# A change to a kernel

A Trainium2 kernel in raw Bass. Each change is traced through the code before it is run; then its result is given, and at the end why.

## The inputs

From the reference program:

~~~python
D_MODEL = 2048
BATCH = 1
SEQ = 256
DEPTH = 2
GRID_W = 64
CTX_LEN = 256
Q_BLOCK = 128
RET_CHUNK = 128
ROPE_THETA = 10000.0
EPS = 1e-6
A_WIDTH = D_MODEL // 2
A_HEADS = 8
A_HEAD_DIM = A_WIDTH // A_HEADS // 2
A_V_DIM = 2 * A_HEAD_DIM
A_QK_WIDTH = 2 * A_HEADS * A_HEAD_DIM
B_WIDTH = D_MODEL - A_WIDTH
B_HEADS = 4
B_V_DIM = B_WIDTH // B_HEADS
B_K_DIM = B_V_DIM // 2
B_QK_WIDTH = B_HEADS * B_K_DIM
EV_SIZES = (A_QK_WIDTH, A_QK_WIDTH, A_WIDTH, A_WIDTH, B_QK_WIDTH, B_QK_WIDTH, B_WIDTH, B_WIDTH)
EV_IN = sum(EV_SIZES)
EV_MIX = A_WIDTH + B_WIDTH
C_HEADS = 16
C_KV_HEADS = 4
C_GROUP = C_HEADS // C_KV_HEADS
C_HEAD_DIM = D_MODEL // C_HEADS
C_WIDTH = C_HEADS * C_HEAD_DIM
C_KV_WIDTH = C_KV_HEADS * C_HEAD_DIM
OD_SIZES = (C_WIDTH, C_KV_WIDTH, C_KV_WIDTH, C_WIDTH)
OD_IN = sum(OD_SIZES)
N_EVEN = (DEPTH + 1) // 2
N_ODD = DEPTH // 2
kernel_name = 'hybrid_diffattn_retention_gqa_dit'
_drawn_inputs = setup_inputs
def setup_inputs(seed: int = 0) -> dict:
    key = jax.random.key(seed)
    ks = jax.random.split(key, 20)
    f32 = jnp.float32
    nrm = lambda k, shape, s: jax.random.normal(k, shape, f32) * s
    heads = jnp.arange(B_HEADS, dtype=f32)
    base_decay = jnp.log(-jnp.log1p(-(2.0 ** (-5.0 - heads))))
    return {
        'x': nrm(ks[0], (BATCH, SEQ, D_MODEL), 1.0),
        'c': nrm(ks[1], (BATCH, D_MODEL), 1.0),
        'ctx': nrm(ks[2], (BATCH, CTX_LEN, D_MODEL), 1.0),
        'c_ctx': nrm(ks[3], (D_MODEL,), 1.0),
        'norm_g': 1.0 + nrm(ks[4], (DEPTH, D_MODEL), 0.02),
        'w_mod': nrm(ks[5], (DEPTH, D_MODEL, 3 * D_MODEL), D_MODEL ** -0.5),
        'b_mod': nrm(ks[6], (DEPTH, 3 * D_MODEL), 0.02),
        'ev_w_in': nrm(ks[7], (N_EVEN, D_MODEL, EV_IN), D_MODEL ** -0.5),
        'ev_w_out': nrm(ks[8], (N_EVEN, EV_MIX, D_MODEL), EV_MIX ** -0.5),
        'diff_lambda': nrm(ks[9], (N_EVEN, 4, A_HEAD_DIM), 0.1),
        'diff_subln': 1.0 + nrm(ks[10], (N_EVEN, A_V_DIM), 0.02),
        'ret_decay': base_decay + nrm(ks[11], (N_EVEN, 2, B_HEADS), 0.05),
        'ret_gn': 1.0 + nrm(ks[12], (N_EVEN, B_HEADS, B_V_DIM), 0.02),
        'od_w_in': nrm(ks[13], (N_ODD, D_MODEL, OD_IN), D_MODEL ** -0.5),
        'od_w_out': nrm(ks[14], (N_ODD, C_WIDTH, D_MODEL), C_WIDTH ** -0.5),
        'qk_norm': 1.0 + nrm(ks[15], (N_ODD, 2, C_HEAD_DIM), 0.02),
        'final_norm': 1.0 + nrm(ks[16], (D_MODEL,), 0.02),
    }
def setup_inputs(seed=0):
    import zlib
    import numpy as np
    out = dict(_drawn_inputs(seed))
    spreads = {}
    factors = {'norm_g': 3.996,
     'diff_lambda': 8.0,
     'diff_subln': 8.0,
     'ret_gn': 8.0,
     'qk_norm': 8.0,
     'final_norm': 2.895}
    for name, (base, spread) in spreads.items():
        noise = np.random.default_rng([zlib.crc32(name.encode()), seed]).standard_normal(out[name].shape)
        drawn = base * np.exp(spread * noise) if base else spread * noise
        out[name] = __import__('jax').numpy.asarray(drawn.astype(out[name].dtype))
    for name, factor in factors.items():
        out[name] = (out[name] * factor).astype(out[name].dtype)
    return out
~~~

## The kernel

This version passes the check below. Parts that the changes do not touch are left out, as marked.

~~~python
import math
from contextlib import ExitStack
import numpy as np
import concourse.bass as bass
from concourse import mybir
F32 = mybir.dt.float32
F32R = mybir.dt.float32r
ALU = mybir.AluOpType
ACT = mybir.ActivationFunctionType
AX_X = mybir.AxisListType.X
P = 128
D_MODEL = 2048
SEQ = 256
CTX = 256
T = SEQ + CTX
# ... lines 16 to 18 left out
KT = D_MODEL // P
NCH = KT // 2
CH = 2 * 512
A_HEADS, A_DIM = 8, 64
B_HEADS, B_DIM = 4, 128
# ... lines 24 to 32 left out
N_B = N_A + NCH * A_HEADS
N_O0 = N_B + 2 * NCH * B_HEADS
# ... lines 35 to 40 stand in the diff
S_END = 201
(R_S, R_LG, R_LAM, R_EXP2, R_PROD, R_NEG, R_SUM, R_REC, R_C2, R_SUB, R_EPS, R_RMS) = (
    0, 32, 40, 41, 43, 45, 47, 49, 51, 52, 53, 54)
R_END = 62
M_SCALE0, M_SHIFT0, M_GATE0, M_SCALE1, M_SHIFT1, M_GATE1 = (16 * i for i in range(6))
# ... lines 46 to 61 left out
def out_blocks():
    for i in range(8):
        first = i < 4
        yield (i, i % 4, range(EARLY) if first else range(EARLY, KT),
               EARLY // 2 * i if first else 4 * (EARLY // 2) + (KT - EARLY) // 2 * (i - 4))
def bass_hybrid_backbone(nc, x_t, w_mod, w_all, small_in, mats_in, trig_in,
                         dist_in, out):
    ctx = ExitStack()
    with ctx:
        def sb(name, shape, dt=F32):
            return ctx.enter_context(nc.sbuf_tensor(name, shape, dt))
        def sem(name):
            return ctx.enter_context(nc.semaphore(name))
# ... lines 75 to 79 left out
        act_hi = sb("act_hi", [P, KT, T], F32R)
        act_lo = sb("act_lo", [P, KT, T], F32R)
        stream = sb("stream", [P, KT, T])
# ... lines 83 to 86 left out
        qk = sb("qk", [P, 2, T])
# ... lines 88 to 90 left out
        prob = sb("prob", [P, 3, 512])
        tmp_o_at = nc.sbuf_base
        tmp_o = sb("tmp_o", [P, 2, 512])
        tmp_r = sb("tmp_r", [P, 2, 512])
        small = sb("small", [P, S_END])
        stat = sb("stat", [P, R_END])
        modv = sb("modv", [P, 2, 96])
# ... lines 98 to 102 left out
        pj = ctx.enter_context(nc.psum_tensor("pj", [P, 4, 512], F32))
        sa = ctx.enter_context(nc.psum_tensor("sa", [P, 512], F32))
        sc = ctx.enter_context(nc.psum_tensor("sc", [P, 512], F32))
        tr = ctx.enter_context(nc.psum_tensor("tr", [P, 512], F32))
# ... lines 107 to 109 left out
        normed = [tmp_r[:, 0, :], tmp_r[:, 1, :], kv[:, 0, :], kv[:, 1, :]]
        modulated = [tmp_o[:, 0, :], tmp_o[:, 1, :], qk[:, 0, :], qk[:, 1, :]]
        depth = len(normed)
        def st(c, n=1):
            return stat[:, c:c + n]
# ... lines 115 to 123 left out
        w_hi_done, w_lo_done, w_used = sem("w_hi_done"), sem("w_lo_done"), sem("w_used")
# ... lines 125 to 128 left out
        ss_sq, ss_add, ss_sum, ss_root, ss_rec, ss_spread, ss_inv = (
            sem("ss_sq"), sem("ss_add"), sem("ss_sum"), sem("ss_root"), sem("ss_rec"), sem("ss_spread"), sem("ss_inv"))
        h_norm, h_lat, h_ctx = sem("h_norm"), sem("h_lat"), sem("h_ctx")
        act_hi_done, act_lo_done = sem("act_hi_done"), sem("act_lo_done")
        scale_ready = sem("scale_ready")
        proj_done = [sem(f"proj_done{i}") for i in range(4)]
        bank_free = [sem(f"bank_free{i}") for i in range(4)]
        x1_lat = sem("x1_lat")
# ... lines 137 to 141 left out
        a_t, a_pt, a_o, a_sq, a_ss, a_root, a_inv, a_spread, a_y, a_out = (
            sem("a_t"), sem("a_pt"), sem("a_o"), sem("a_sq"), sem("a_ss"), sem("a_root"), sem("a_inv"),
            sem("a_spread"), sem("a_y"), sem("a_out"))
# ... lines 145 to 147 left out
        b_s, b_pt, b_o, b_ocopy, b_mean, b_xc, b_sq, b_var, b_root, b_inv, b_spread, b_y, b_out = (
            sem("b_s"), sem("b_pt"), sem("b_o"), sem("b_ocopy"), sem("b_mean"), sem("b_xc"), sem("b_sq"),
            sem("b_var"), sem("b_root"), sem("b_inv"), sem("b_spread"), sem("b_y"), sem("b_out"))
        cq_sq, cq_ss, cq_root, cq_inv, cq_spread, cq_n, cq_rot, cq_sin, cq_cos, cq_rope = (
            sem("cq_sq"), sem("cq_ss"), sem("cq_root"), sem("cq_inv"), sem("cq_spread"),
            sem("cq_n"), sem("cq_rot"), sem("cq_sin"), sem("cq_cos"), sem("cq_rope"))
        ck_sq, ck_ss, ck_root, ck_inv, ck_spread, ck_n, ck_rot, ck_sin, ck_cos, ck_rope = (
            sem("ck_sq"), sem("ck_ss"), sem("ck_root"), sem("ck_inv"), sem("ck_spread"),
# ... lines 156 to 163 left out
        def past(eng, s, value):
            if not isinstance(value, int) or value > 0:
# ... lines 166 to 171 stand in the diff
        def evacs_b(b, blk, t):
            return 8 + 2 * b + blk if t < 3 else 8
        def evacs_o0(i, t):
            return 16 + i if t < 3 else 8 + i
        def evacs_c(j, blk, t):
            return 24 + 3 * j + blk if t < 2 else (24 if t == 2 else 16) + 2 * j + blk
        def evacs_o1(i, t):
            return 36 + i if t < 2 else (32 if t == 2 else 24) + i
        def done_c(j, blk, t):
            return {0: 24 + 3 * j + blk, 1: 24 + 2 * j + blk, 2: 16 + 2 * j + blk}[t]
        def done_out(layer, i, t):
            return ((16, 16, 8), (36, 32, 24))[layer][t] + i
        @block.sync
        def _(sp):
# ... lines 186 to 236 left out
            for i, fb, kts, n0 in out_blocks():
# ... lines 238 to 241 left out
                if i < 4:
# ... lines 243 to 245 left out
                    else:
                        sp.wait_ge(bank_free[3], evacs_o0(i, 3))
                    sp.dma_start(aux[:, 0:4, :], x_t[4 * fb:4 * fb + 4].rearrange("k p t -> p k t")) \
                        .then_inc(xr_loaded, 16)
            sp.wait_ge(a_rope, A_HEADS)
            sp.dma_start(trig[:, :, :], trig_in[1]).then_inc(trig_loaded, 16)
            def body_c(j, first=False):
# ... lines 253 to 259 stand in the diff
            body_c(0, True)
            with sp.Fori(1, C_KV) as j:
                body_c(j)
            with sp.Fori(0, 7) as i:
                for c in range(AHEAD, WSLOTS + AHEAD):
                    load_w(N_O1 + WSLOTS * i + c, c)
# ... lines 266 to 272 left out
        def _(pe):
# ... lines 274 to 298 left out
            def project(n0, kt, ntiles, ncols, free_count, act_base=None, kts=range(KT), slot0=0):
                c, k2 = (kt - kts[0]) // 2, kt % 2
                slot, width = (slot0 + c) % WSLOTS, P * ntiles
                if k2 == 0:
                    pe.wait_ge(w_lo_done, n0 + c + 1)
                if act_base is not None:
                    pe.wait_ge(act_lo_done, act_base + kt + 1)
                for t in range(ntiles):
                    if kt == kts[0]:
                        past(pe, bank_free[t], free_count(t))
                    cols = slice(k2 * width + P * t, k2 * width + P * t + P)
                    acc = pj[:, t, 0:ncols]
                    wh, wl = w_hi[:, slot, cols], w_lo[:, slot, cols]
                    mm(acc, wh, act_hi[:, kt, 0:ncols], start=(kt == kts[0]), stop=False)
                    mm(acc, wh, act_lo[:, kt, 0:ncols], start=False, stop=False)
                    last = mm(acc, wl, act_hi[:, kt, 0:ncols], start=False, stop=(kt == kts[-1]))
                    if kt == kts[-1] and t < ntiles - 1:
                        last.then_inc(proj_done[t], 1)
                if k2 == 1:
                    last.then_inc(w_used, 1)
# ... lines 319 to 322 left out
            def token_sums(dst, tiles):
                for i, parts in enumerate(tiles):
# ... lines 325 to 332 stand in the diff
            def sum_mod(it):
                pe.wait_ge(m_lat, 2 * NCH * (it + 1))
                pe.wait_ge(m_ctx, 2 * NCH * (it + 1))
                for v in range(2):
                    for f in range(4):
                        last = mm(sa[:, 4 * v + f:4 * v + f + 1], m_acc[:, v, P * f:P * f + P], ones[:, 0:1],
# ... lines 339 to 345 left out
            def attend_a(a, s):
# ... lines 347 to 394 left out
                if s == 14:
                    pe.wait_ge(a_sq, a + 1)
                    pe.wait_ge(a_exp, 8 * a + 8)
                    token_sums(sc, [[tmp_r[:, 0, P * i:P * i + P]] for i in range(4)]).then_inc(a_ss, 1)
# ... lines 399 to 405 stand in the diff
                for i in range(4 if q < 2 else 2):
                    last = tp(tr[:, P * i:P * i + P], prob[:, 2, P * i:P * i + P], ident)
                last.then_inc(a_t, 1)
            def retain_b(b, s):
                if s == 0:
                    if isinstance(b, int) and b == 0:
# ... lines 412 to 414 left out
                    pe.wait_ge(bank_free[0], 8 + 2 * b + 2)
                    pe.wait_ge(bank_free[1], 8 + 2 * b + 1)
# ... lines 417 to 456 left out
                if s == 12:
                    pe.wait_ge(b_ocopy, 2 * b + 2)
                    pe.wait_ge(b_pt, 3 * b + 3)
                    for e in range(2):
                        last = mm(sa[:, :], ones, tmp_o[:, e, :], start=(e == 0), stop=(e == 1))
                    last.then_inc(b_mean, 1)
                if s == 16:
                    pe.wait_ge(b_sq, 2 * b + 2)
                    token_sums(sc, [[tmp_r[:, e, P * i:P * i + P] for e in range(2)] for i in range(4)]) \
# ... lines 466 to 472 stand in the diff
                    past(pe, c_exp, 8 * j)
                    token_sums(sa, [[tmp_o[:, i // 4, P * (i % 4):P * (i % 4) + P]] for i in range(8)]) \
# ... lines 475 to 481 stand in the diff
                        mm(bank[:, :], rot_c, qk[:, i, :], start=True, stop=True).then_inc(cq_rot, 1)
            def attend_c(j, s):
# ... lines 484 to 486 left out
                if s == 1:
                    pe.wait_ge(ck_sq, j + 1)
                    pe.wait_ge(m_out, 13 + j)
                    token_sums(sa, [[tmp_o[:, 0, P * i:P * i + P]] for i in range(4)]).then_inc(ck_ss, 1)
                    past(pe, c_out, 4 * j)
                    for i in range(4):
                        last = tp(ov[:, P * i:P * i + P], kv[:, 1, P * i:P * i + P], ident)
# ... lines 494 to 500 stand in the diff
                if s >= 11 and (s - 11) % 2 == 0 and (s - 11) // 2 < 8:
                    u = (s - 11) // 2
                    pe.wait_ge(c_p, 8 * j + u + 1)
                    past(pe, c_pt, 8 * j + u)
                    for i in range(4):
                        last = tp(tr[:, P * i:P * i + P], prob[:, u % 2, P * i:P * i + P], ident)
# ... lines 507 to 520 left out
                if s >= 15 and (s - 15) % 4 == 0 and (s - 15) // 4 < 4:
# ... lines 522 to 524 left out
                        pe.wait_ge(c_vtok, j + 1)
                    past(pe, c_out, 4 * j + g)
# ... lines 527 to 536 stand in the diff
                else:
                    for kt in (2 * c, 2 * c + 1):
                        project(n - c, kt, 4, T, lambda t: 0, 0, slot0=n - c)
                for g in range(MOD0_GROUPS):
                    if n == turn_at[g]:
                        spread_rows(g)
# ... lines 543 to 552 stand in the diff
                    attend_a(a, kt)
            body_a(1, 0)
            with pe.Fori(2, A_HEADS) as h:
                body_a(h, h - 1)
            def body_b(b, first=False):
                for s in range(2 * KT):
                    blk, kt = s // KT, s % KT
# ... lines 560 to 568 left out
            for i, fb, kts, n0 in out_blocks():
                for kt in kts:
                    project(N_O0 + n0, kt, 4, T, lambda t: evacs_o0(i, t), KT if i in (0, 4) else None, kts, n0)
                    if i < 4:
                        retain_b(B_HEADS - 1, EARLY * i + kt)
                if i == 3:
# ... lines 575 to 589 stand in the diff
            body_c(0, True)
            body_c(1)
            with pe.Fori(2, C_KV) as j:
# ... lines 593 to 604 stand in the diff
            act.wait_ge(consts_loaded, 32)
            f(st(R_S, 32), sm(S_C, 32), ACT.Silu).then_inc(s_whole, 1)
            act.wait_ge(s_whole, 1)
            act.wait_ge(zeroed, 2)
            f(vector_parts[:, :, 0:2], st(R_S, 32).rearrange("p (k v) -> p k v", v=2), ACT.Copy).then_inc(s_ready, 1)
# ... lines 610 to 623 stand in the diff
                f(w_hi[:, c % WSLOTS, 0:width], w_raw[:, c % WSLOTS, 0:width], ACT.Copy).then_inc(w_hi_done, 1)
            def loads(n, c):
# ... lines 626 to 648 stand in the diff
                    f(v_tok[:, :, 0:P], ov[:, :].rearrange("p (i d) -> p i d", i=4), ACT.Copy).then_inc(a_vtok, 1)
                if s == 1:
                    act.wait_ge(a_rope, a + 1)
                    for i in range(2):
                        f(op_hi[:, i, :], qk[:, i, :], ACT.Copy).then_inc(a_hi, 1)
                if s in (6, 8, 10, 12):
# ... lines 655 to 657 left out
                    f(pt[:, q // 2, 0:n, P * (q % 2):P * (q % 2) + P],
                      tr[:, 0:P * n].rearrange("p (i d) -> p i d", i=n), ACT.Copy).then_inc(a_pt, 1)
# ... lines 660 to 749 left out
            def evac_a(h):
                act.wait_ge(proj_done[1], h + 1)
                past(act, a_s, 8 * h)
                f(qk[:, 1, :], pj[:, 1, :], ACT.Copy).then_inc(bank_free[1], 1)
                act.wait_ge(w_used, N_A + NCH * (h + 1))
                f(stream[:, bass.ds(h, 1), :], pj[:, 3:4, :], ACT.Silu).then_inc(bank_free[3], 1)
            for n in range(AHEAD):
                split_hi(n, n)
            for n, (kind, what, c) in enumerate(prologue()):
                split_hi(n + AHEAD, n + AHEAD)
                k = n - FIRST_SQUARE
                if 0 <= k < KT:
                    act.wait_ge(x_loaded[k // 4], 16)
# ... lines 763 to 775 stand in the diff
                for kt in range(KT):
                    if kt % 2 == 0:
# ... lines 778 to 784 left out
            def body_b(b, first=False):
                n0 = N_B + 2 * NCH * b
                for s in range(2 * KT):
# ... lines 788 to 797 left out
                    if s == 2 * KT - 1:
                        act.wait_ge(proj_done[1], 8 + 2 * b + 2)
                        f(stream[:, bass.ds(2 * b + 8, 1), :], pj[:, 1:2, :], ACT.Copy).then_inc(bank_free[1], 1)
                        act.wait_ge(w_used, n0 + 2 * NCH)
                        f(stream[:, bass.ds(2 * b + 9, 1), :], pj[:, 2:3, :], ACT.Copy).then_inc(bank_free[2], 1)
                    if not first:
# ... lines 804 to 806 left out
            body_b(0, True)
# ... lines 808 to 822 stand in the diff
                    act.wait_ge(*((a_out, k + 1) if k < A_HEADS else (b_out, k - A_HEADS + 1)))
                    act_split(i, k, stream[:, k, :])
                else:
                    act.wait_ge(c_out, k + 1)
                    act_split(i, k, stream[:, k, SEQ:T])
            for k in range(4):
                o_hi(1, k, N_O0 - NCH)
            for i, fb, kts, n0 in out_blocks():
                for kt in kts:
                    if kt % 2 == 0:
                        c = n0 + (kt - kts[0]) // 2 + AHEAD
                        split_hi(N_O0 + c, c)
                    if i == 0 and kt + 4 < EARLY:
                        o_hi(1, kt + 4, N_O0 - NCH)
                    if i == 3 and kt >= EARLY - 4:
# ... lines 838 to 858 stand in the diff
                            else:
                                act.wait_ge(w_used, n0 + NCH)
                            f(stream[:, bass.ds(4 * j + t, 1), SEQ:T], pj[:, t:t + 1, 0:SEQ], ACT.Copy) \
                                .then_inc(bank_free[t], 1)
                    if s == KT + 4:
                        for t in range(4):
                            act.wait_ge(bank_free[t], evacs_c(j, 0, t) + 1)
                        gates = stream[:, bass.ds(4 * j, 4), SEQ:T]
                        f(gates, gates, ACT.Silu).then_inc(c_gate, 1)
                    if s == 2 * KT - 1:
                        for t in (1, 3):
                            if t < 3:
                                act.wait_ge(proj_done[t], done_c(j, 1, t) + 1)
                            else:
                                act.wait_ge(w_used, n0 + 2 * NCH)
                            past(act, c_s, 8 * j)
                            f(qk[:, t // 2, SEQ * (t % 2):SEQ * (t % 2) + SEQ], pj[:, t, 0:SEQ], ACT.Copy) \
                                .then_inc(bank_free[t], 1)
                    if s == 3 * KT - 1:
                        act.wait_ge(w_used, n0 + 3 * NCH)
                        past(act, c_vt, j)
                        f(kv[:, 1, :], pj[:, 1, :], ACT.Copy).then_inc(bank_free[1], 1)
                    if not first:
# ... lines 882 to 884 left out
            body_c(1)
# ... lines 886 to 906 stand in the diff
            for k in range(KT):
# ... lines 908 to 920 stand in the diff
            def tt(out_, a, b, op):
                return ve.tensor_tensor(out_, a, b, op)
            ve.memset(st(R_EPS), EPS)
            ve.memset(prob[:, 1, :], 0.0).then_inc(zeroed, 1)
# ... lines 925 to 927 left out
            tt(st(R_PROD + 1, 1), sm(S_DL + 2), sm(S_DL + 3), ALU.mult).then_inc(setup_v, 1)
            ve.tensor_scalar(st(R_SUB), sm(S_SUBLN), 1.0 - LAMBDA_INIT, None, ALU.mult).then_inc(setup_v, 1)
            ve.wait_ge(zeroed, 1)
            def add_square(count, k, n):
                ve.wait_ge(ss_sq, count)
                past(ve, ss_add, count - 1)
                tt(prob[:, 1, 0:n], prob[:, 1, 0:n], tmp_r[:, k % 2, 0:n], ALU.add).then_inc(ss_add, 1)
            def mod0_out(g):
                col = (M_SCALE0, M_SHIFT0)[g % 2] + 4 * (g // 2)
# ... lines 937 to 941 left out
                if g % 2 == 1:
                    col = M_SCALE0 + 4 * (g // 2)
# ... lines 944 to 948 left out
            def copy_rows(g):
                ve.wait_ge(w_used, mod_end[g])
                past(ve, row_spread, g - 1)
                ve.tensor_copy(m_acc[0:4, g % 2, :], (tr, sa)[g % 2][0:4, :]).then_inc(row_copied, 1)
            def finish_scale(layer):
                c0 = M_SCALE1
                for v in range(2):
                    ve.scalar_tensor_tensor(modv[:, v, c0:c0 + 16], modv[:, v, c0:c0 + 16], 1.0,
                                            sm(S_G + 16 * layer, 16), ALU.add, ALU.mult).then_inc(scale_ready, 1)
                ve.wait_ge(scale_ready, 2 * PAIRS + 2)
            def split_lo(n, c, width=CH):
                ve.wait_ge(w_hi_done, n + 1)
                s = c % WSLOTS
# ... lines 962 to 984 stand in the diff
                if c == 0:
                    past(ve, m_sum, it)
                for k2 in range(2):
                    for v in range(vectors):
                        k = 2 * c + k2
                        src, coef, acc = m_raw[:, c % MSLOTS, 512 * k2:512 * k2 + 512], st(R_S + 2 * k + v), m_acc[:, v, :]
# ... lines 991 to 996 left out
            def mod_out(it, vectors=2):
                ve.wait_ge(m_sum, it + 1)
                for v in range(vectors):
                    last = ve.tensor_tensor(modv[:, v, bass.ds(4 * it + 4 * MOD0_GROUPS, 4)], sa[:, 4 * v:4 * v + 4],
# ... lines 1001 to 1006 left out
            def h_step(layer, k, first, last):
                if k == first:
# ... lines 1009 to 1015 stand in the diff
                        ve.wait_ge(a_hi, 2 * a + i + 1)
                        tt(op_lo[:, i, :], qk[:, i, :], op_hi[:, i, :].bitcast(F32), ALU.subtract) \
                            .then_inc(a_lo, 1)
                    if not (isinstance(a, int) and a == 0):
# ... lines 1020 to 1179 left out
            for n, (kind, what, c) in enumerate(prologue()):
# ... lines 1181 to 1194 left out
                if n in runs:
                    first, last = runs[n]
# ... lines 1197 to 1213 left out
            def body_b(b, first=False):
                n0 = N_B + 2 * NCH * b
                for s in range(2 * KT):
# ... lines 1217 to 1230 left out
                    if s == 2 * KT - 1:
                        ve.wait_ge(proj_done[0], 8 + 2 * b + 2)
                        ve.tensor_copy(kv[:, 1, :], pj[:, 0, :]).then_inc(bank_free[0], 1)
# ... lines 1234 to 1239 left out
            body_b(0, True)
            ve.wait_ge(dist_loaded, 16)
# ... lines 1242 to 1247 stand in the diff
                        ve.wait_ge(proj_done[t], done_out(layer, i, t) + 1)
                    else:
                        ve.wait_ge(w_used, (N_O0, N_O1)[layer] + block_end[i])
                    for v in range(n // 256):
                        cols = slice(256 * v, 256 * v + 256)
                        tile = stream[:, 4 * fb + t, cols]
                        old = aux[:, t, cols] if layer == 0 and i < 4 else tile
                        col = (M_GATE0, M_GATE1)[layer] + 4 * fb + t
                        ve.scalar_tensor_tensor(tile, pj[:, t, cols], modv[:, v, col:col + 1], old, ALU.mult,
# ... lines 1257 to 1263 stand in the diff
                ve.wait_ge(act_hi_done, n + 1)
                cols = slice(0, T) if i == 1 else slice(SEQ, T)
                width = T if i == 1 else SEQ
                tt(act_lo[:, k, 0:width], stream[:, k, cols], act_hi[:, k, 0:width].bitcast(F32), ALU.subtract) \
                    .then_inc(act_lo_done, 1)
            for k in range(4):
                o_lo(1, k)
            for i, fb, kts, n0 in out_blocks():
# ... lines 1272 to 1283 left out
                if i < 4:
                    ve.wait_ge(xr_loaded, 16 * (fb + 1))
                if i == 3:
                    ve.wait_ge(b_dc, B_HEADS)
                    ve.memset(prob[:, 1, :], 0.0).then_inc(zeroed, 1)
# ... lines 1289 to 1309 stand in the diff
                                .then_inc(bank_free[t], 1)
                    if s == 2 * KT - 1:
                        for t in (0, 2):
                            ve.wait_ge(proj_done[t], done_c(j, 1, t) + 1)
                            past(ve, c_s, 8 * j)
                            ve.tensor_copy(qk[:, t // 2, 0:SEQ], pj[:, t, 0:SEQ]).then_inc(bank_free[t], 1)
                    if s == 3 * KT - 1:
                        ve.wait_ge(proj_done[0], done_c(j, 2, 0) + 1)
                        ve.tensor_copy(kv[:, 0, :], pj[:, 0, :]).then_inc(bank_free[0], 1)
# ... lines 1319 to 1325 stand in the diff
            ve.tensor_scalar(sm(S_QK), sm(S_QK), C_DIM ** -0.5, None, ALU.mult).then_inc(setup_v, 1)
            ve.wait_ge(setup_v, 4)
            ve.wait_ge(trig_loaded, 32)
            body_c(0, True)
            body_c(1)
# ... lines 1331 to 1346 stand in the diff
                    ve.wait_ge(c_t, 8 * C_KV)
# ... lines 1348 to 1356 stand in the diff
                    .then_inc(out_ready, 1)
def _rotation(dim):
    axis, half = dim // 2, dim // 4
# ... lines 1360 to 1366 left out
def _angles(dim):
    axis, half = dim // 2, dim // 4
# ... lines 1369 to 1380 left out
def kernel(**inputs):
# ... lines 1382 to 1384 left out
    def chunks(w, blocks):
        cols = [np.concatenate([w[:, s:s + n] for s, n in b], 1) for b in blocks]
# ... lines 1387 to 1405 left out
    for n, (kind, what, c) in enumerate(prologue()):
        if kind == "mod":
            third = 1 - what % 2
            cols = 2048 * third + 512 * (what // 2)
# ... lines 1410 to 1419 left out
        for i, fb, kts, n0 in out_blocks():
# ... lines 1421 to 1450 left out
~~~

## The check

Each version is built for the chip and then run in the instruction-level simulator with its race detector on. The run must end, and the outputs must be finite and agree with the reference within bounds. A version can fail by a data race, a semaphore race, a deadlock, NaN or inf, wrong values, a read of memory that it has not written, or a refusal by the build. The simulator fills memory that was never written with NaN and refuses most reads of bytes that still belong to an earlier tile.

## Change 1, to the kernel above

~~~diff
--- before.py
+++ after.py
@@ -35,6 +35,9 @@
 N_C = N_O0 + NCH * 4
 N_O1 = N_C + 3 * NCH * C_KV
 N_END = N_O1 + NCH * 4
+LAT, CONTEXT = range(SEQ // P), range(SEQ // P, T // P)
+ADDED_LAT, ADDED_CTX = 2 * KT, 2 * KT + 4
+CTX_SUMS, CTX_SPREAD, CTX_INPUT = 4, 6, 12
 EARLY = 12
 S_C, S_G, S_B, S_SUBLN, S_DECAY, S_GN, S_QK, S_FN, S_DL = 0, 32, 64, 160, 161, 169, 177, 179, 195
 S_SEL = 199
@@ -166,6 +169,8 @@
                 eng.wait_ge(s, value)
         mod_end = {what: n + 1 for n, (kind, what, c) in enumerate(prologue()) if kind == "mod" and c == NCH - 1}
         runs = input_runs()
+        def normed_context(layer, k):
+            return 2 * KT * layer + k + 1
         turn_at = [mod_end[g] + (g < 3) for g in range(MOD0_GROUPS)]
         def evacs_a(h, t):
             return h
@@ -253,7 +258,7 @@
                 for c in range(3 * NCH):
                     load_w(N_C + 3 * NCH * j + c + AHEAD, c + AHEAD,
                            CH // 2 if 2 * NCH <= c + AHEAD < 3 * NCH else CH)
-                    if first and c >= NCH and c % 2 == 0:
+                    if first and NCH <= c and c % 2 == 0:
                         load_m_lat(12 + j, (c - NCH) // 2)
                     elif not first and c % 3 == 0:
                         load_m_lat(12 + j, c // 3)
@@ -325,8 +330,8 @@
                     for n, part in enumerate(parts):
                         last = mm(dst[:, i:i + 1], part, ones[:, 0:1], start=(n == 0), stop=(n == len(parts) - 1))
                 return last
-            def spread(banks, n):
-                for i in range(n):
+            def spread(banks, columns):
+                for i in columns:
                     last = tp(banks[i // 4][:, P * (i % 4):P * (i % 4) + P],
                               st(R_RMS + i).to_broadcast([P, P]), ident)
                 return last
@@ -399,7 +404,7 @@
                 if s == 15:
                     pe.wait_ge(a_inv, a + 1)
                     pe.wait_ge(a_pt, 4 * a + 4)
-                    spread([tr], 4).then_inc(a_spread, 1)
+                    spread([tr], range(4)).then_inc(a_spread, 1)
             def transposes_a(a, q):
                 pe.wait_ge(a_p, 4 * a + q + 1)
                 past(pe, a_pt, 4 * a + q)
@@ -466,7 +471,7 @@
                         .then_inc(b_var, 1)
                 if s == 18:
                     pe.wait_ge(b_inv, b + 1)
-                    spread([sc], 4).then_inc(b_spread, 1)
+                    spread([sc], range(4)).then_inc(b_spread, 1)
             def norm_q_c(j, s):
                 if s == 35:
                     pe.wait_ge(cq_sq, 2 * j + 2)
@@ -475,7 +480,9 @@
                         .then_inc(cq_ss, 1)
                 if s == 38:
                     pe.wait_ge(cq_inv, j + 1)
-                    spread([sa, sc], 8).then_inc(cq_spread, 1)
+                    if isinstance(j, int) and j == 0:
+                        pe.wait_ge(ss_inv, 3)
+                    spread([sa, sc], range(8)).then_inc(cq_spread, 1)
                 if s == 41:
                     pe.wait_ge(cq_n, 2 * j + 2)
                     for i, bank in enumerate((sa, sc)):
@@ -494,7 +501,7 @@
                     last.then_inc(c_vt, 1)
                 if s == 3:
                     pe.wait_ge(ck_inv, j + 1)
-                    spread([sa], 4).then_inc(ck_spread, 1)
+                    spread([sa], range(4)).then_inc(ck_spread, 1)
                 if s == 5:
                     pe.wait_ge(ck_n, j + 1)
                     mm(sc[:, 0:SEQ], rot_c, kv[:, 0, 0:SEQ], start=True, stop=True).then_inc(ck_rot, 1)
@@ -527,10 +534,12 @@
                     for i in range(4):
                         last = mm(ov[:, 0:SEQ], v_tok[:, i, 0:P], pt[:, g % 2, i, :], start=(i == 0), stop=(i == 3))
                     last.then_inc(c_o, 1)
-            def spread_inverse(i, n):
-                token_sums(sc, [[prob[:, 1, P * t:P * t + P]] for t in range(n // P)]).then_inc(ss_sum, 1)
+            def norm_sums(tiles):
+                token_sums(sc[:, tiles[0]:tiles[-1] + 1], [[prob[:, 1, P * t:P * t + P]] for t in tiles]) \
+                    .then_inc(ss_sum, 1)
+            def norm_spread(i, tiles):
                 pe.wait_ge(ss_rec, i + 1)
-                spread([sc], n // P).then_inc(ss_spread, 1)
+                spread([sc], tiles).then_inc(ss_spread, 1)
             for n, (kind, what, c) in enumerate(prologue()):
                 if kind == "mod":
                     mod_rows(what, c, n)
@@ -543,10 +552,9 @@
                 if n == FIRST_SQUARE + KT + 1:
                     pe.wait_ge(setup_a, 2)
                     pe.wait_ge(ss_add, KT)
-                    token_sums(sc, [[prob[:, 1, P * t:P * t + P]] for t in range(4)]).then_inc(ss_sum, 1)
+                    norm_sums(range(4))
                 if n == FIRST_SQUARE + KT + 2:
-                    pe.wait_ge(ss_rec, 1)
-                    spread([sc], 4).then_inc(ss_spread, 1)
+                    norm_spread(0, range(4))
             def body_a(h, a):
                 for kt in range(KT):
                     project(N_A + NCH * h, kt, 4, T, lambda t: evacs_a(h, t))
@@ -575,15 +583,22 @@
                     pe.wait_ge(b_xc, 2 * B_HEADS)
                     sum_mod(11)
             pe.wait_ge(m_out, 12)
-            pe.wait_ge(ss_add, 2 * KT)
+            pe.wait_ge(ss_add, ADDED_LAT)
             pe.wait_ge(b_y, 2 * B_HEADS)
-            spread_inverse(1, T)
+            norm_sums(LAT)
+            norm_spread(1, LAT)
             def body_c(j, first=False):
                 for s in range(3 * KT):
                     blk, kt = s // KT, s % KT
                     n0 = N_C + 3 * NCH * j + NCH * blk
                     project(n0, kt, 4 if blk < 2 else 2, SEQ if blk < 2 else T, lambda t: evacs_c(j, blk, t),
-                            2 * KT if first and blk == 0 else None)
+                            {0: 2 * KT, 2: 3 * KT}.get(blk) if first else None)
+                    if first and s == CTX_SUMS:
+                        pe.wait_ge(ss_add, ADDED_CTX)
+                        pe.wait_ge(ss_inv, 2)
+                        norm_sums(CONTEXT)
+                    if first and s == CTX_SPREAD:
+                        norm_spread(2, CONTEXT)
                     if not first:
                         attend_c(j - 1, s)
                     norm_q_c(j, s)
@@ -593,12 +608,13 @@
                 body_c(j)
             for i, fb, kts, n0 in out_blocks():
                 for kt in kts:
-                    project(N_O1 + n0, kt, 4, SEQ, lambda t: evacs_o1(i, t), 3 * KT if i in (0, 4) else None, kts,
+                    project(N_O1 + n0, kt, 4, SEQ, lambda t: evacs_o1(i, t), 4 * KT if i in (0, 4) else None, kts,
                             n0)
                     if i < 4:
                         attend_c(C_KV - 1, EARLY * i + kt)
-            pe.wait_ge(ss_add, 3 * KT)
-            spread_inverse(2, SEQ)
+            pe.wait_ge(ss_add, ADDED_CTX + KT)
+            norm_sums(LAT)
+            norm_spread(3, LAT)
         @block.scalar
         def _(act):
             f = act.activation
@@ -610,14 +626,16 @@
             act.wait_ge(setup_p, 1)
             f(st(R_EXP2, 2), sc[:, 0:2], ACT.Exp).then_inc(setup_a, 1)
             f(st(R_LG, 8), sm(S_DECAY, 8), ACT.Exp).then_inc(setup_a, 1)
-            def root_of_mean(i, n):
+            def root_of_mean(i, tiles):
                 act.wait_ge(ss_sum, i + 1)
                 act.wait_ge(setup_v, 2)
-                f(st(R_RMS, n // P), sc[:, 0:n // P], ACT.Sqrt, bias=st(R_EPS), scale=1.0 / D_MODEL) \
+                f(st(R_RMS + tiles[0], len(tiles)), sc[:, tiles[0]:tiles[-1] + 1], ACT.Sqrt, bias=st(R_EPS),
+                  scale=1.0 / D_MODEL) \
                     .then_inc(ss_root, 1)
-            def keep_inverse(i):
+            def keep_inverse(i, tiles):
                 act.wait_ge(ss_spread, i + 1)
-                f(prob[:, 2, :], sc[:, :], ACT.Copy).then_inc(ss_inv, 1)
+                cols = slice(P * tiles[0], P * tiles[-1] + P)
+                f(prob[:, 2, cols], sc[:, cols], ACT.Copy).then_inc(ss_inv, 1)
             def split_hi(n, c, width=CH):
                 past(act, w_used, n - WSLOTS + 1)
                 act.wait_ge(w_loaded[c % WSLOTS], loads(n, c))
@@ -626,23 +644,25 @@
                 return (n - c % WSLOTS) * (16 // WSLOTS) + 16
             def act_split(i, k, full):
                 f(act_hi[:, k, 0:full.shape[-1]], full, ACT.Copy).then_inc(act_hi_done, 1)
-            def h_half(layer, k):
-                i = KT * layer + k
+            def h_context(layer, k):
                 c_scale, c_shift = ((M_SCALE0, M_SHIFT0), (M_SCALE1, M_SHIFT1))[layer]
-                act.wait_ge(h_norm, i + 1)
+                act.wait_ge(h_norm, normed_context(layer, k))
                 act.wait_ge(scale_ready, 2 * (k // 4 + 1) if layer == 0 else 2 * PAIRS + 2)
-                past(act, act_lo_done, 2 * KT * layer + k - depth + 1)
+                past(act, act_lo_done, 3 * KT * layer + k - depth + 1)
                 f(modulated[k % depth][:, SEQ:T], normed[k % depth][:, SEQ:T], ACT.Identity,
                   bias=modv[:, 1, c_shift + k:c_shift + k + 1], scale=modv[:, 1, c_scale + k:c_scale + k + 1]) \
                     .then_inc(h_ctx, 1)
-            def h_step(layer, k, first, last):
+            def h_step(layer, k, first, last, cols):
                 if k == first:
-                    h_half(layer, k)
+                    h_context(layer, k)
                 if k < last:
-                    h_half(layer, k + 1)
+                    h_context(layer, k + 1)
                 act.wait_ge(h_ctx, KT * layer + k + 1)
                 act.wait_ge(h_lat, KT * layer + k + 1)
-                act_split(layer, k, modulated[k % depth])
+                f(act_hi[:, k, cols], modulated[k % depth][:, cols], ACT.Copy).then_inc(act_hi_done, 1)
+            def h_latents_hi(k):
+                act.wait_ge(h_lat, KT + k + 1)
+                f(act_hi[:, k, 0:SEQ], modulated[k % depth][:, 0:SEQ], ACT.Copy).then_inc(act_hi_done, 1)
             def attend_a(a, s):
                 if s == 0:
                     act.wait_ge(a_vt, a + 1)
@@ -763,13 +783,13 @@
                     past(act, ss_add, k - depth + 1)
                     f(normed[k % depth], stream[:, k, :], ACT.Square).then_inc(ss_sq, 1)
                 if n == FIRST_SQUARE + KT + 1:
-                    root_of_mean(0, T)
+                    root_of_mean(0, range(4))
                 if n == FIRST_SQUARE + KT + 2:
-                    keep_inverse(0)
+                    keep_inverse(0, range(4))
                 if n in runs:
                     first, last = runs[n]
                     for k in range(first, last + 1):
-                        h_step(0, k, first, last)
+                        h_step(0, k, first, last, slice(0, T))
             evac_a(0)
             def body_a(h, a):
                 n0 = N_A + NCH * h
@@ -808,15 +828,22 @@
             body_b(1)
             with act.Fori(2, B_HEADS) as b:
                 body_b(b)
-            def squares(i, fb, tiles, n):
+            def squares(layer, fb, added, n):
                 for t in range(4):
-                    if i == 1:
+                    if layer == 0:
                         act.wait_ge(x1_lat, 4 * (4 + fb) + t + 1)
-                    act.wait_ge(bank_free[t], (evacs_o0, evacs_o1)[i - 1](4 + fb, t) + 1)
-                    act.wait_ge(ss_add, tiles + t - 1)
-                    f(tmp_r[:, t % 2:t % 2 + 1, 0:n], tiles_of(tiles - KT * i, t, n), ACT.Square).then_inc(ss_sq, 1)
-            def tiles_of(first, t, n):
-                return stream[:, bass.ds(first + t, 1), 0:n]
+                    act.wait_ge(bank_free[t], (evacs_o0, evacs_o1)[layer](4 + fb, t) + 1)
+                    act.wait_ge(ss_add, added + t - 1)
+                    f(tmp_r[:, t % 2, 0:n], stream[:, 4 * fb + t, 0:n], ACT.Square).then_inc(ss_sq, 1)
+            def last_squares(half):
+                act.wait_ge(ss_add, 2 * KT - 4)
+                cols = (slice(0, SEQ), slice(SEQ, T))[half]
+                for t in range(4):
+                    if half == 0:
+                        act.wait_ge(x1_lat, 28 + t + 1)
+                    else:
+                        act.wait_ge(bank_free[t], evacs_o0(7, t) + 1)
+                    f(normed[t][:, cols], stream[:, KT - 4 + t, cols], ACT.Square).then_inc(ss_sq, 1)
             def o_hi(i, k, n_last):
                 act.wait_ge(w_used, n_last + k // 2 + 1)
                 if i == 1:
@@ -838,21 +865,31 @@
                         o_hi(1, kt + 4, N_O0 - NCH)
                     if i < 4:
                         retain_b(B_HEADS - 1, EARLY * i + kt)
-                if i >= 4:
-                    squares(1, fb, KT + 4 * fb, T)
-            root_of_mean(1, T)
-            keep_inverse(1)
+                if 4 <= i < 7:
+                    squares(0, fb, KT + 4 * fb, T)
+            last_squares(0)
+            root_of_mean(1, LAT)
+            keep_inverse(1, LAT)
             for k in range(4):
-                h_step(1, k, 0, KT - 1)
+                h_latents_hi(k)
+            last_squares(1)
             def body_c(j, first=False):
                 n0 = N_C + 3 * NCH * j
                 for s in range(3 * KT):
                     if first and s + 4 < KT:
-                        h_step(1, s + 4, 0, KT - 1)
+                        h_latents_hi(s + 4)
+                    if first and s == CTX_SUMS:
+                        root_of_mean(2, CONTEXT)
+                    if first and s == CTX_SPREAD:
+                        keep_inverse(2, CONTEXT)
+                    if first and CTX_INPUT <= s < CTX_INPUT + KT:
+                        h_step(1, s - CTX_INPUT, 0, KT - 1, slice(SEQ, T))
                     if s % 2 == 0:
                         c = s // 2 + AHEAD
                         split_hi(n0 + c, c, CH // 2 if 2 * NCH <= c < 3 * NCH else CH)
                     if s == KT - 1:
+                        if first:
+                            act.wait_ge(h_norm, normed_context(1, 3))
                         for t in (1, 3):
                             if t < 3:
                                 act.wait_ge(proj_done[t], done_c(j, 0, t) + 1)
@@ -886,21 +923,21 @@
             with act.Fori(2, C_KV) as j:
                 body_c(j)
             for k in range(4):
-                o_hi(3, k, N_O1 - NCH)
+                o_hi(4, k, N_O1 - NCH)
             for i, fb, kts, n0 in out_blocks():
                 for kt in kts:
                     if kt % 2 == 0 and n0 + (kt - kts[0]) // 2 + AHEAD < 4 * NCH:
                         c = n0 + (kt - kts[0]) // 2 + AHEAD
                         split_hi(N_O1 + c, c)
                     if i == 0 and kt + 4 < EARLY:
-                        o_hi(3, kt + 4, N_O1 - NCH)
+                        o_hi(4, kt + 4, N_O1 - NCH)
                     if i == 3 and kt >= EARLY - 4:
-                        o_hi(3, kt + 4, N_O1 - NCH)
+                        o_hi(4, kt + 4, N_O1 - NCH)
                     if i < 4:
                         attend_c(C_KV - 1, EARLY * i + kt)
                 if i >= 4:
-                    squares(2, fb, 2 * KT + 4 * fb, SEQ)
-            root_of_mean(2, SEQ)
+                    squares(1, fb, ADDED_CTX + 4 * fb, SEQ)
+            root_of_mean(3, LAT)
         @block.gpsimd
         def _(pool):
             pool.wait_ge(zeroed, 1)
@@ -908,13 +945,17 @@
                 pool.wait_ge(ss_sq, k + 1)
                 past(pool, ss_add, k)
                 pool.tensor_tensor(prob[:, 1, :], prob[:, 1, :], normed[k % depth], ALU.add).then_inc(ss_add, 1)
-            for layer in range(2):
-                pool.wait_ge(ss_inv, layer + 1)
+            pool.wait_ge(ss_inv, 1)
+            for k in range(KT):
+                past(pool, h_lat, k - depth + 1)
+                past(pool, h_ctx, k - depth + 1)
+                pool.tensor_tensor(normed[k % depth], stream[:, k, :], prob[:, 2, :], ALU.mult).then_inc(h_norm, 1)
+            for half, cols, read in ((0, slice(0, SEQ), h_lat), (1, slice(SEQ, T), h_ctx)):
+                pool.wait_ge(ss_inv, half + 2)
                 for k in range(KT):
-                    i = KT * layer + k
-                    past(pool, h_lat, i - depth + 1)
-                    past(pool, h_ctx, i - depth + 1)
-                    pool.tensor_tensor(normed[k % depth], stream[:, k, :], prob[:, 2, :], ALU.mult) \
+                    if k >= depth:
+                        pool.wait_ge(read, KT + k - depth + 1)
+                    pool.tensor_tensor(normed[k % depth][:, cols], stream[:, k, cols], prob[:, 2, cols], ALU.mult) \
                         .then_inc(h_norm, 1)
         @block.vector
         def _(ve):
@@ -962,23 +1003,18 @@
                 tt(w_lo[:, s, 0:width], w_raw[:, s, 0:width], w_hi[:, s, 0:width].bitcast(F32), ALU.subtract) \
                     .then_inc(w_lo_done, 1)
             def h_tile(layer, k):
-                i = KT * layer + k
                 c_scale, c_shift = ((M_SCALE0, M_SHIFT0), (M_SCALE1, M_SHIFT1))[layer]
-                past(ve, act_hi_done, act_count(layer, k) - depth + 1)
-                past(ve, act_lo_done, act_count(layer, k) - depth + 1)
-                ve.wait_ge(h_norm, i + 1)
+                past(ve, act_hi_done, 2 * KT * layer + k - depth + 1)
+                past(ve, act_lo_done, 2 * KT * layer + k - depth + 1)
+                ve.wait_ge(h_norm, KT * layer + k + 1)
                 if layer == 0:
                     ve.wait_ge(scale_ready, 2 * (k // 4 + 1))
                 ve.tensor_scalar(modulated[k % depth][:, 0:SEQ], normed[k % depth][:, 0:SEQ],
                                  modv[:, 0, c_scale + k:c_scale + k + 1], modv[:, 0, c_shift + k:c_shift + k + 1],
                                  ALU.mult, ALU.add).then_inc(h_lat, 1)
-            def act_count(layer, k):
-                return 2 * KT * layer + k
-            def h_lo(layer, k):
-                i = act_count(layer, k)
-                ve.wait_ge(act_hi_done, i + 1)
-                ve.wait_ge(h_ctx, KT * layer + k + 1)
-                tt(act_lo[:, k, :], modulated[k % depth], act_hi[:, k, :].bitcast(F32), ALU.subtract) \
+            def h_lo(k, cols, splits):
+                ve.wait_ge(act_hi_done, splits + 1)
+                tt(act_lo[:, k, cols], modulated[k % depth][:, cols], act_hi[:, k, cols].bitcast(F32), ALU.subtract) \
                     .then_inc(act_lo_done, 1)
             def mod_chunk(it, c, vectors=2):
                 ve.wait_ge(m_loaded[c % MSLOTS], (2 * NCH // 4) * 16 * it + 16 * (c // MSLOTS + 1))
@@ -1009,7 +1045,11 @@
                     h_tile(layer, k)
                 if k < last:
                     h_tile(layer, k + 1)
-                h_lo(layer, k)
+                if layer == 0:
+                    ve.wait_ge(h_ctx, k + 1)
+                    h_lo(k, slice(0, T), k)
+                else:
+                    h_lo(k, slice(0, SEQ), 2 * KT + k)
             def attend_a(a, s):
                 if s == 1:
                     for i in range(2):
@@ -1242,6 +1282,21 @@
             body_b(1)
             with ve.Fori(2, B_HEADS) as b:
                 body_b(b)
+            def last_half(half):
+                cols = (slice(0, SEQ), slice(SEQ, T))[half]
+                for t in range(4):
+                    if t < 3:
+                        ve.wait_ge(proj_done[t], done_out(0, 7, t) + 1)
+                    else:
+                        ve.wait_ge(w_used, N_O0 + block_end[7])
+                    tile, col = stream[:, KT - 4 + t, cols], M_GATE0 + KT - 4 + t
+                    ve.scalar_tensor_tensor(tile, pj[:, t, cols], modv[:, half, col:col + 1], tile, ALU.mult,
+                                            ALU.add).then_inc(bank_free[t] if half else x1_lat, 1)
+                for t in range(4):
+                    count = 2 * KT - 4 + 4 * half + t
+                    ve.wait_ge(ss_sq, count + 1)
+                    ve.wait_ge(ss_add, count)
+                    tt(prob[:, 1, cols], prob[:, 1, cols], normed[t][:, cols], ALU.add).then_inc(ss_add, 1)
             def residual(layer, i, fb, n):
                 for t in range(4):
                     if t < 3:
@@ -1257,7 +1312,7 @@
                                                 ALU.add).then_inc(x1_lat if v < n // 256 - 1 else bank_free[t], 1)
                 if i >= 4:
                     for t in range(4):
-                        add_square(KT * (layer + 1) + 4 * fb + t + 1, t, n)
+                        add_square((KT, ADDED_CTX)[layer] + 4 * fb + t + 1, t, n)
             block_end = {i: n0 + len(kts) // 2 for i, fb, kts, n0 in out_blocks()}
             def o_lo(i, k):
                 n = KT * i + k
@@ -1289,21 +1344,31 @@
                     ve.wait_ge(zeroed, 3)
                     mod_out(11)
                     ve.wait_ge(m_out, 12)
-                residual(0, i, fb, T)
-            finish_scale(1)
+                    finish_scale(1)
+                if i < 7:
+                    residual(0, i, fb, T)
+            last_half(0)
             ve.wait_ge(ss_root, 2)
-            ve.reciprocal(st(R_RMS, 4), st(R_RMS, 4)).then_inc(ss_rec, 1)
+            ve.reciprocal(st(R_RMS, 2), st(R_RMS, 2)).then_inc(ss_rec, 1)
             for k in range(4):
                 h_step(1, k, 0, KT - 1)
+            last_half(1)
             def body_c(j, first=False):
                 n0 = N_C + 3 * NCH * j
                 for s in range(3 * KT):
                     if first and s + 4 < KT:
                         h_step(1, s + 4, 0, KT - 1)
+                    if first and s == CTX_SUMS:
+                        ve.wait_ge(ss_root, 3)
+                        ve.reciprocal(st(R_RMS + CONTEXT[0], 2), st(R_RMS + CONTEXT[0], 2)).then_inc(ss_rec, 1)
+                    if first and CTX_INPUT <= s < CTX_INPUT + KT:
+                        h_lo(s - CTX_INPUT, slice(SEQ, T), 3 * KT + s - CTX_INPUT)
                     if s % 2 == 0:
                         c = s // 2 + AHEAD
                         split_lo(n0 + c, c, CH // 2 if 2 * NCH <= c < 3 * NCH else CH)
                     if s == KT - 1:
+                        if first:
+                            ve.wait_ge(h_norm, normed_context(1, 3))
                         for t in (0, 2):
                             ve.wait_ge(proj_done[t], done_c(j, 0, t) + 1)
                             ve.tensor_copy(stream[:, bass.ds(4 * j + t, 1), SEQ:T], pj[:, t:t + 1, 0:SEQ]) \
@@ -1319,7 +1384,7 @@
                     if not first:
                         attend_c(j - 1, s)
                     norm_q_c(j, s)
-                    if first and s >= KT and s % 4 == 1:
+                    if first and KT <= s and s % 4 == 0:
                         mod_chunk(12 + j, (s - KT) // 4, 1)
                     elif not first and s % 6 == 1:
                         mod_chunk(12 + j, s // 6, 1)
@@ -1331,16 +1396,16 @@
             with ve.Fori(2, C_KV) as j:
                 body_c(j)
             for k in range(4):
-                o_lo(3, k)
+                o_lo(4, k)
             for i, fb, kts, n0 in out_blocks():
                 for kt in kts:
                     c = n0 + (kt - kts[0]) // 2 + AHEAD
                     if kt % 2 == 0 and c < 4 * NCH:
                         split_lo(N_O1 + c, c)
                     if i == 0 and kt + 4 < EARLY:
-                        o_lo(3, kt + 4)
+                        o_lo(4, kt + 4)
                     if i == 3 and kt >= EARLY - 4:
-                        o_lo(3, kt + 4)
+                        o_lo(4, kt + 4)
                     if i < 4:
                         attend_c(C_KV - 1, EARLY * i + kt)
                 if i == 3:
@@ -1348,9 +1413,9 @@
                     ve.memset(prob[:, 1, :], 0.0).then_inc(zeroed, 1)
                     ve.wait_ge(zeroed, 4)
                 residual(1, i, fb, SEQ)
-            ve.wait_ge(ss_root, 3)
-            ve.reciprocal(st(R_RMS, SEQ // P), st(R_RMS, SEQ // P)).then_inc(ss_rec, 1)
-            ve.wait_ge(ss_spread, 3)
+            ve.wait_ge(ss_root, 4)
+            ve.reciprocal(st(R_RMS, 2), st(R_RMS, 2)).then_inc(ss_rec, 1)
+            ve.wait_ge(ss_spread, 4)
             for k in range(KT):
                 tile = stream[:, k, 0:SEQ]
                 ve.scalar_tensor_tensor(tile, tile, sm(S_FN + k), sc[:, 0:SEQ], ALU.mult, ALU.mult) \
~~~

### Trace

1. Hunks in order.
   - Constants: LAT=0..1, CONTEXT=2..3, ADDED_LAT=32, ADDED_CTX=36, CTX_SUMS/SPREAD/INPUT=4/6/12.
   - `normed_context` = 32+k+1 for layer 1.
   - SP: condition respelled.
   - PE: `spread` takes columns, so its callers pass ranges. `norm_q_c` gains a `ss_inv` wait. `norm_sums` and `norm_spread` are new. `body_c` sums and spreads the context at s=4 and s=6. Bases become 3*KT and 4*KT.
   - ACT: root and inverse per half, `h_context`, `h_latents_hi`, `last_squares`. Context split runs at s=12..27.
   - Pool: latents of layer 1 first, then context.
   - DVE: `last_half`, `h_lo` by columns, `finish_scale` inside i==3, a second reciprocal, `mod_chunk` on s%4==0, `o_lo(4)`.

2. `ss_sq`/`ss_add` counts. Layer 0 gives 16. Blocks 4, 5, 6 bring it to 28 through `(KT, ADDED_CTX)[layer] + 4 * fb + t + 1`. `last_half(0)` uses count 28..31, reaching 32 = ADDED_LAT. `last_half(1)` reaches 36 = ADDED_CTX. The final layer ends at 52 = `ADDED_CTX + KT`. Each add waits `ss_add >= count`, its predecessor, so the read-modify-write of `prob[:, 1]` is ordered. The counts agree.

3. Do the last squares overwrite live data? `normed[0..1]` is `tmp_r`, read by the adds of block 6; `ss_add >= 28` covers those. `x1_lat >= 28+t+1` matches four increments per block. The second half waits `bank_free` >= 24 (t<3) or 16 (t=3), raised by `last_half(1)`. Columns SEQ:T of `normed` are disjoint from Pool's latent writes. Nothing collides.

4. `h_norm`: 16, then 32 after latents, 48 after context. DVE `h_tile(1,k)` waits 16+k+1; ACT waits 32+k+1. Pool omits a reader wait for k<4. For latents, `ss_inv >= 2` follows the sums, which follow the adds that read those bytes. For context, `ss_inv >= 3` follows the `ss_add >= 36` sums. Later trips wait `read` at 16+k-3, the reader of tile k-4. Both halves are ordered.

5. `act_hi_done`/`act_lo_done`: 16, 32 after the first output input, 48 latents, 64 context, 80 last. ACT emits latents 0..3 before the body and 4..15 at s=0..11. Context 0..15 is at s=12..27, and DVE has the same order. `h_lo(k, SEQ:T, 3*KT+k)` waits 48+k+1. `h_context` waits 48+k-3, the lo split of context k-4. PE block 0 asks 32+kt+1 and block 2 asks 48+kt+1; the output asks 64+. Block 1 reads only columns 0:SEQ, already covered. Good.

6. Is `sc` shared safely? Latent sums go to columns 0..1, the latent spread to 0:256. `pe.wait_ge(ss_inv, 2)` precedes the context sums at columns 2..3, so ACT's read of the bank is over. `norm_spread(2)` waits `ss_rec >= 3`, which follows ACT's root read. At s=38 `ss_inv >= 3` guards the next write of `sc`. Start flags clear bits, not data, per the Trainium skill's PSUM page, and each spread is a transpose that overwrites. R_RMS+2..3 are written by ACT and inverted by DVE before the read.

7. Deadlock at s=4? PE needs chunk 2 of weights and latent tile 4, both issued by DVE in earlier trips if AHEAD is at least 1. DVE then waits `ss_root >= 3`, from ACT after PE's sums; the sums need only `last_half(1)`. At s=6 PE needs chunk 3, and the reciprocal was at DVE s=4. At s=12 `h_context(0)` needs `h_norm` 33, free once `ss_inv` is 3. ACT at s=3 wants h_lat of tile 7, written by DVE at s=2. No cycle appears.

8. Before the body: PE's `project` waits for `bank_free` from `last_half(1)`, while DVE first runs `h_step` 0..3. That needs ACT `h_latents_hi(0..3)`, issued before `last_squares(1)`. Tile 4 of `h_tile` needs `act_hi_done` 33 and Pool tile 4, which needs h_lat 17. This closes.

9. Scale of layer 1: `finish_scale(1)` now follows `ve.wait_ge(m_out, 12)`. Columns through 79 are then present if MOD0_GROUPS is 8 (definition left out). ACT waits `2 * PAIRS + 2`. DVE waits within `finish_scale`.

10. `stream[:, 0..3, SEQ:T]` is overwritten at s=15 while Pool reads context there. Both engines wait `h_norm >= 36`, Pool's finished tile 3. Tiles 4..7 come at the next head, whose block follows block 2 and thus all of `act_lo_done` 64. `kv` at s=47 is covered the same way.

11. `qk` at s=31. Modulated[2] and [3] are `qk`. ACT writes `qk[:, 0:2, SEQ:T]` after `proj_done[1]` or `w_used`; DVE reads context tiles 14 and 15 from the same columns at its s=26 and s=27. Block 1 carries no `act_lo_done` wait. PE's end of block 1 needs weight chunk 15, split by DVE at s=30-2*AHEAD. With AHEAD=1 that is s=28, after both reads. With AHEAD=2 it is s=26, before the tile 15 read. ACT's own last lo wait is `act_lo_done >= 60`. AHEAD and the load waits are left out, so the edge cannot be proved or refuted. In time, the read needs only ACT's s=27 split, while PE must still finish block 1. An actual overlap is remote, though an unordered pair is possible. DVE's writes at 0:SEQ are safe: ACT's reads there preceded `act_hi_done` 48.

12. `tmp_o` squares for q begin after s=31 and depend on evacuated `qk`; the waits of that part are left out.

13. Final norm: `ss_sum`, `ss_root`, `ss_rec` and `ss_spread` each reach 4 and are waited at 4. Operands are legal: Pool touches only SBUF; ACT and DVE read one PSUM tensor. Prologue uses of `h_step` pass `slice(0, T)` and wait `h_ctx` k+1, as needed.

14. Weighing: counts, buffers and waits agree. The riskiest new access is DVE's late read of context tile 15 in `qk` against ACT's s=31 write. Only the weight-split order, `pe.wait_ge(w_lo_done, n0 + c + 1)`, could close it, depending on an unseen AHEAD. No printed line establishes a failure, so the forecast is a pass, with a race as the main alternative.

Verdict before the run: it passes the check (chance of passing: 62 in 100).

### Result

The version failed with a data race.

~~~text
RaceCondition: Single-core race (core 0)
WRITE(qk) without proper synchronization with prior op READ(qk) which is DVE instruction #1223, but this WRITE is only synchronized with DVE instructions through #1219.
Prior Instruction I-11880 : DVE TensorTensor wait:S[act_hi_done]>=63 out=[dt.float32r@act_lo_set+7424:[[8192, 128], [1, 256]]] in=[dt.float32@qk_set+256:[[1024, 128], [1, 256]], dt.float32@act_hi_set+7424:[[8192, 128], [1, 256]]] op=AluOpType.subtract  update:S[act_lo_done]++1
Current Instruction I-8971 : ACT Activation wait:S[proj_done1]>=26 out=[dt.float32@qk_set+256:[[1024, 128], [1, 256]]] in=[dt.float32@pj_set+512:[[2048, 128], [1, 256]], 0, 1, 0] func=ActivationFunctionType.Copy  update:S[bank_free1]++1
~~~

## Trying a fix

Step 11 found this pair. The prior DVE read waits `act_hi_done` 63, so it is `h_lo` of context tile 14 in `qk[:, 0, SEQ:T]`; ACT's evacuation of bank 1 overwrites it. Tile 15 and bank 3 have the same gap. ACT needs `act_lo_done` at 64 before both writes.

~~~diff
--- before.py
+++ after.py
@@ -904,4 +904,6 @@
                         f(gates, gates, ACT.Silu).then_inc(c_gate, 1)
                     if s == 2 * KT - 1:
+                        if first:
+                            act.wait_ge(act_lo_done, 4 * KT)
                         for t in (1, 3):
                             if t < 3:
~~~

The count reaches 64 only after context tiles 14 and 15 are subtracted at DVE's s=26 and s=27, so both `qk` writes become ordered. ACT has issued all 64 high splits by s=27, so no wait cycle follows, and increments past 64 come after later ACT splits. The latent halves and `kv` are already ordered through `act_hi_done` and `h_norm`. A hidden race in left-out query code remains the main risk. Chance of passing: 83 in 100.

The patched version passed the check.

The run confirms that one wait for `act_lo_done` at 64 closes the race and completes; the patched version was not run on a chip. It cures the fault and keeps the change. The single wait asks for more than bank 1's copy needs: that copy needs 63, and only bank 3's needs 64, so a wait per bank inside the loop should do. Another place is PE's block 1, with `3 * KT` as its base too; neither was tried.

## Why change 1 failed

A write by one engine must be synchronized with every prior read of its bytes by another engine; the race detector's message applies that rule. Before the change, the full-width split had to bring `act_lo_done` to 48 in block 0, where PE waited on every tile, so block 1's evacuation was ordered after it. The Trainium skill's architecture page calls unsynced concurrent access to the same memory a real hazard, so a chip could compute a wrong low part.

The trace in hindsight. Step 11 reached the right buffer, engines and missing wait, then let it go: "An actual overlap is remote, though an unordered pair is possible." The check asks for an ordering edge, and the odds of overlap were assumed without checking.

Its arithmetic needed one more line. Chunk 15 is split at s=30-2*AHEAD, so AHEAD=1 orders both reads, AHEAD=2 leaves tile 15 open, and AHEAD=3 puts the split at s=24 and leaves tile 14 open too. The trace tried only 1 and 2, and so named tile 15. The message names tile 14, which fits 3: after the split come two `mod_chunk` operations and the low splits of tiles 13 and 14, four instructions, matching #1219 to #1223 (likely, since AHEAD is left out).

The printed code already showed that block 1 has `None` as its base and that ACT's own count stops at 60. Step 14 then wrote "counts, buffers and waits agree", which was false for `qk`, and passed the version although only weight prefetch could order the pair.

To carry over. When a split or copy is moved to a later block, check each later overwrite of its source buffer for a wait that covers the last moved read. An order that exists only through weight prefetch depth should be counted out for each tile, never dismissed as unlikely in time.
